# A change to a kernel

A Trainium2 kernel in raw Bass. Each change is traced through the code before it is run; then its result is given, and at the end why.

## The inputs

From the reference program:

~~~python
D_MODEL = 1024
BATCH = 1
SEQ = 256
DEPTH = 1
PLE_DIM = 256
HEAD_DIM = 64
A_Q_HEADS = 8
A_KV_HEADS = 2
A_GROUP = A_Q_HEADS // A_KV_HEADS
A_WINDOW = 128
B_HEADS = 8
B_PATTERNS = ((128, 1), (512, 4), (2048, 16))
N_HEADS_TOTAL = A_Q_HEADS + B_HEADS
A_Q = A_Q_HEADS * HEAD_DIM
A_KV = A_KV_HEADS * HEAD_DIM
B_W = B_HEADS * HEAD_DIM
D_IN = A_Q + 2 * A_KV + 3 * B_W
D_MIX = A_Q + B_W
D_FF = 2816
NUM_BUCKETS = 32
MAX_DISTANCE = 2048
BLOCK = 128
EPS = 1e-6
NEG_INF = -1e30
DEPTH_2 = 2
CTX_LEN = 256
GRID_W = 64
N_HEADS = 8
N_KV_HEADS = 2
KV_GROUP = N_HEADS // N_KV_HEADS
HEAD_DIM_2 = 128
ATTN_WIDTH = N_HEADS * HEAD_DIM_2
KV_WIDTH = N_KV_HEADS * HEAD_DIM_2
ROPE_AXIS_DIM = HEAD_DIM_2 // 2
ROPE_THETA = 10000.0
Q_BLOCK = 128
HYENA_WIDTH = D_MODEL // 2
HYENA_PROJ = 3 * HYENA_WIDTH
SHORT_CONV = 3
FILTER_EMB = 33
FILTER_BANDS = (FILTER_EMB - 1) // 2
FILTER_HIDDEN = 64
FILTER_OUT_GAIN = 0.05
DECAY_TARGET = 1e-2
FAST_DECAY_PCT = 0.3
SLOW_DECAY_PCT = 1.5
def setup_inputs(seed=0):
    out = dict(first_inputs(seed))
    for name, value in second_inputs(seed + 1).items():
        if name != "x":
            out[name + "_2"] = value
    return out
def setup_inputs(seed=0):
    import zlib
    import numpy as np
    out = dict(_drawn_inputs(seed))
    spreads = {}
    factors = {'sinks': 8.0,
     'ffn2_post_g': 3.675,
     'ple_pre_g': 4.846,
     'ctx_2': 3.844,
     'b_mod_2': 4.042,
     'q_norm_2': 8.0,
     'k_norm_2': 8.0,
     'conv_b_2': 8.0,
     'filt_freq_2': 3.848}
    for name, (base, spread) in spreads.items():
        noise = np.random.default_rng([zlib.crc32(name.encode()), seed]).standard_normal(out[name].shape)
        drawn = base * np.exp(spread * noise) if base else spread * noise
        out[name] = jnp.asarray(drawn.astype(out[name].dtype))
    for name, factor in factors.items():
        out[name] = (out[name] * factor).astype(out[name].dtype)
    return out
~~~

## The kernel

This version passes the check below. Parts that the changes do not touch are left out, as marked.

~~~python
from contextlib import ExitStack
import numpy as np
import concourse.bass as bass
from concourse import mybir
F32 = mybir.dt.float32
F32R = mybir.dt.float32r
ALU = mybir.AluOpType
ACT = mybir.ActivationFunctionType
AX = mybir.AxisListType
P = 128
D = 1024
KT = D // P
TX = 256
TB = 2 * TX
DFF = 2816
FT = DFF // P
# ... lines 17 to 107 left out
FIRST, TOTAL = {}, 0
for _name, _n in STAGES:
    FIRST[_name] = TOTAL
# ... lines 111 to 128 left out
MODC = 24
# ... lines 130 to 141 left out
S_BANK = ((6, 7, 4, 3), (4, 5, 1, 3))
MAIN = MODC
# ... lines 144 to 154 stand in the diff
LATER_AT = 4
LATER_RING = 4
SUMMED = (11, 15, 20)
def mod_slot(t):
    if t < AT_ATTENTION:
        return 2
    if t < AT_BORDER:
# ... lines 162 to 182 stand in the diff
    return sum(m not in ROWED for m in range(n_norm + 1))
def roots_done(n_norm, t=0):
    return sum(2 if m in ROWED else 1 for m in range(n_norm)) + 1 + t
def recips_done(n_norm, t=0):
    return sum(2 if m in ROWED or m in ROW_BANK else 1 for m in range(n_norm)) + 1 + t
def split_parts(c):
    return c + 1 + sum(h <= c for h in SPLIT_HALVES)
# ... lines 190 to 195 left out
def steps(eng, stage, body, tail=0, least=3):
    n, c0 = CHUNKS[stage], FIRST[stage]
    head = least + (n - least - tail) % 3
    turns = (n - head - tail) // 3
    if turns < 2 or stage in ("ffn1_dn", "b1_in", "ffn2_dn"):
        head, turns, tail = n, 0, 0
    for j in range(head):
        body(None, j, c0 + j)
    if turns:
        with eng.Fori(0, turns) as i:
            for u in range(3):
                body(i, head + u, c0 + head + u)
    for j in range(n - tail, n):
        body(None, j, c0 + j)
def two_blocks_kernel(nc, d):
    with ExitStack() as ctx:
        sems = {}
        def S(name):
            if name not in sems:
                sems[name] = ctx.enter_context(nc.semaphore(name))
            return sems[name]
# ... lines 217 to 248 left out
        MRAW = [at(f"MRAW{i}", [P, 4, 512], off) for i, off in
                enumerate((A + 24 * K, A + 32 * K, A + 40 * K, 120 * K, 132 * K, 56 * K, 80 * K))]
        MROW = at("MROW", [P, 512], A + 24 * K)
        POOL_IN = [at("POOL_IN0", [P, 2, 2, 512], 96 * K), at("POOL_IN1", [P, 2, 2, 512], 112 * K)]
# ... lines 253 to 303 left out
        PAR = at("PAR", [P, 4, P], 202 * K)
        SEL = PAR[:, 3, 32:71]
# ... lines 306 to 321 left out
        PS = ctx.enter_context(nc.psum_tensor("PS", [P, 8, 512], F32))
# ... lines 323 to 326 left out
        def par(name, first=0, n=1):
# ... lines 328 to 366 left out
        def bank_free(eng, layer, q):
            before = max(c for c in range(q) if WIN_BANK[c] == WIN_BANK[q])
            if WIN[layer][before][0] == "hy":
                eng.wait_ge(S("hy_taps"), 24 * layer + 4 * HY_TURN[layer][before] + 4)
            else:
                eng.wait_ge(S("qkv_ev"), 6 * layer + sum(kind != "hy" for kind, _ in WIN[layer][:before + 1]))
# ... lines 373 to 384 left out
        def acc_ready(eng, stage, inst, m, n):
            banks = KT if n == TB else KT // 2
            b = m if n == TB else m // 2
            if b < banks - 1:
                eng.wait_ge(S("acc"), (0, 3, 6, 13)[inst] + b + 1)
            else:
                eng.wait_ge(S("pe_done"), FIRST[stage] + FT // 2)
# ... lines 392 to 403 left out
        def pooled_raw(n):
            return MRAW[2][:, 2 * (n % 2):2 * (n % 2) + 2, :]
        def pooled_acc(n, v):
# ... lines 407 to 413 stand in the diff
            for n, (dst, name) in enumerate(((FW[layer][0], "filt_w1_2"), (FW[layer][1], "filt_w2_2"), (FW[layer][2], "filt_w3_2"),
                                             (FW4[layer], "filt_w4_2"))):
                for t in range(2):
                    rows = slice(FH * t, FH * t + (FE if n == 0 else FH))
                    eng.dma_start(dst[rows, :], d[name][layer]).then_inc(S(("filter", "late")[layer]), 16)
            eng.dma_start(HBR[layer][:, :], d["hyena_bias_2"][layer:layer + 1, :]).then_inc(S(("filter", "late")[layer]), 16)
            eng.dma_start(DEC[layer][:, :, :], d["decay"].rearrange("(t p) n -> p t n", p=P))\
               .then_inc(S(("filter", "late")[layer]), 16)
        def dft_table(eng, sem):
            eng.dma_start(DFT[:, :, :], d["dft"].rearrange("(t p) n -> p t n", p=P)).then_inc(S(sem), 16)
        def load_rows(eng, name):
# ... lines 425 to 429 left out
            for a in range(0, P, width):
                eng.dma_start(GS[row:row + rows, g, a:a + width], flat.rearrange("(r n) -> r n", n=width))\
# ... lines 432 to 434 left out
        def _(sp):
            def load(i, c, src, dst, half=lambda ap, t: ap[:, t * (ap.shape[1] // 2):(t + 1) * (ap.shape[1] // 2), :]):
                if c >= RING:
                    sp.wait_ge(S("lo_done"), lin(i, 3, lo_parts(c - RING)))
                if c < HALVED:
                    for part, sem in enumerate((f"raw{c}", f"raw_end{c}")):
                        ks = slice(KT // 2 * part, KT // 2 * part + KT // 2)
                        for t in range(2):
                            sp.dma_start(half(dst(RAW[:, c, :]), t)[:, ks, :], half(src, t)[:, ks, :]).then_inc(S(sem), 16)
                    return
                for t in range(2):
                    sp.dma_start(half(dst(RAW[:, c % RING, :]), t), half(src, t)).then_inc(S(f"raw{c % RING}"), 16)
            def cols(w, n_first, k=KT, width=2 * P):
                return w.rearrange("(k p) n -> p k n", p=P)[:, :, bass.ds(n_first, width)]
# ... lines 449 to 455 stand in the diff
                elif mod_slot(t) >= 3 and mod_turns(t) == 1:
                    sp.wait_ge(S("pe_done"), FIRST["b1_in"])
                    sp.wait_ge(S("bias_out"), 16)
                elif t == AT_BORDER:
                    sp.wait_ge(S("a_pv"), 4)
                if mod_before(t) is not None:
                    sp.wait_ge(S("mod_used"), mod_used_by(mod_before(t)))
                r, k = t // 8, t % 8
                src = d["w_mod_2"][0][P * k:P * k + P, 2048 * r:2048 * r + 2048]
                sp.dma_start(MRAW[mod_slot(t)][:, :, :], src.rearrange("p (b n) -> p b n", b=4)).then_inc(S(f"mod_raw{mod_slot(t)}"), 16)
            def later_load(i):
                if i == 0:
                    sp.wait_ge(S("late"), FILTER_LOADS + 48)
                elif i >= LATER_RING:
                    sp.wait_ge(S("mod_acc"), later_steps(i - LATER_RING))
                r, half, k = LATER[i]
                src = d["w_mod_2"][1][P * k:P * k + P, 2048 * r:2048 * r + 2048]
                sp.dma_start(LRAW[i % LATER_RING][:, :, :], src.rearrange("p (b n) -> p b n", b=4)[:, :, TX * half:TX * half + TX])\
                  .then_inc(S(f"mod_raw{i % LATER_RING}"), 16)
# ... lines 475 to 478 left out
            def gate_up(stage, w, layer=None):
                view = w.rearrange("(k p) (t n) -> p k t n", p=P, t=2)
                def body(i, j, c):
                    load(i, c, view[:, :, :, bass.ds(lin(i, 3 * P, j * P), P)],
                         lambda r: r.rearrange("p (k t n) -> p k t n", k=KT, t=2), lambda ap, t: ap[:, :, t, :])
                    if layer == 0 and i is None and j == 2:
                        for name in PAR_AT:
                            if PAR_AT[name][0] == 0 and name != FIRST_GAIN:
                                load_rows(sp, name)
                    if layer == 0 and i is None and j == 4:
                        sp.dma_start(PST[:, :, :], d["p"][0, 0].rearrange("(t p) n -> p t n", p=P)).then_inc(S("in_rows"), 16)
                        sp.dma_start(CS[:, :, :], d["ctx_2"][0].rearrange("(t p) n -> p t n", p=P)).then_inc(S("in_rows"), 16)
                    if layer == 1 and j == 0:
                        for t in range(AT_BORDER, MAIN):
                            mod_load(t)
                    if stage == "gu0":
                        later_loads(j - 4)
                if layer is None and stage != "gu0":
                    steps(sp, stage, body)
                else:
                    for j in range(FT):
                        body(None, j, FIRST[stage] + j)
            def down(stage, w):
# ... lines 502 to 508 stand in the diff
                    if stage == "dn0" and i is None and j == FT // 2 - 2:
                        sp.wait_ge(S("h"), FT * 3)
                        sp.dma_start(HFK[:, :, :], tap_rows).then_inc(S("tables"), 16)
                        sp.dma_start(DFTK[:, :, :], d["dft"].rearrange("(t p) n -> p t n", p=P)[:, :, TX:TB]).then_inc(S("tables"), 16)
                steps(sp, stage, body, tail=2)
            def plain(stage, w, first=0):
# ... lines 515 to 521 stand in the diff
                        sp.wait_ge(S("pe_done"), FIRST["ple_proj"])
                        dft_table(sp, "dft")
                steps(sp, stage, body)
# ... lines 525 to 582 left out
        def _(pool):
# ... lines 584 to 594 left out
            def add_squares(count, n_norm):
                pool.wait_ge(S("n_sq"), squares_before(n_norm + 1))
                for r, w in enumerate((4, 2, 1)):
                    if r:
                        pool.wait_ge(S("n_pre"), 3 * count + r)
                    pool.tensor_tensor(SQ1[:, 0:w, :], SQ1[:, 0:w, :], SQ1[:, w:2 * w, :], ALU.add).then_inc(S("n_pre"), 1)
# ... lines 601 to 613 stand in the diff
                src = bass.AP(tensor=bias_rows.tensor, offset=8 * b * 384, ap=[[1, P], [384, 8], [1, TX]])
                pool.dma_start(BIAS[b][:, :, :], src).then_inc(S("bias_out"), 16)
            def tap_weights(layer):
                pool.wait_ge(S(("filter", "late")[layer]), FILTER_LOADS)
                for r, op in enumerate((ALU.add, ALU.subtract)):
                    pool.tensor_tensor(FWS[layer][:, r, :], FW4[layer][:, 0:HW], FW4[layer][:, HW:2 * HW], op).then_inc(S("f_w"), 1)
            def x_update(u, ks=range(KT)):
                for k in ks:
                    pool.wait_ge(S("xt"), KT * (u // 2) + k + 1)
                    pool.tensor_tensor(X[:, k, 0:TX], X[:, k, 0:TX], TU[:, k, :], ALU.add).then_inc(S("xu"), 1)
# ... lines 624 to 631 left out
            for g in range(4):
                pool.wait_ge(S("a_rs"), g + 1)
                block = SB0[g][:, :, :]
# ... lines 635 to 640 stand in the diff
            for layer in range(2):
                if layer == 1:
                    ctx_over_rms(2)
                pool.wait_ge(S("hy_v"), HT * (layer + 1))
                for g in range(GROUPS[layer]):
                    front = HY[:, 8:12, TX * g:TX * g + P]
                    back = HY[:, 8:12, TX * g + P:TX * g + TX][:, :, ::-1]
                    for r, op in enumerate((ALU.add, ALU.subtract)):
# ... lines 649 to 666 left out
        def _(act):
# ... lines 668 to 675 left out
            def split_h(i, inst, stage, j, hb, shi, n):
                act.wait_ge(S("h"), lin(i, 6, FT * inst + 2 * j + 2))
                if j >= RING:
                    act.wait_ge(S("pe_done"), lin(i, 3, FIRST[stage] + j - RING + 1))
                act.activation(shi[:, j % RING, :, 0:n], hb[:, bass.ds(lin(i, 6, 2 * j), 2), 0:n], ACT.Copy)\
                   .then_inc(S("hs_hi"), 1)
            def first_hidden(inst, hb, shi, n):
# ... lines 683 to 688 stand in the diff
                    act.activation(CSQ[:, k:k + 4, :], X[:, k:k + 4, TX:TB], ACT.Square).then_inc(S("xmc"), 4)
# ... lines 690 to 692 left out
            def context_his(ks):
                for k in ks:
# ... lines 695 to 704 stand in the diff
                act.activation(HA[layer][:, l, :], FU[layer][:, 1, :], ACT.Sin).then_inc(S("f_h"), 1)
            def down(stage, inst, hb, shi, n):
                def body(i, j, c):
                    if inst < 2 and j == FT // 2 - 1:
                        root_table()
# ... lines 710 to 717 stand in the diff
                        context_squares()
                    if inst == 1 and j == 4:
                        context_std()
                    if inst == 1 and j in (7, 8):
                        context_his(range(4 * (j - 7), 4 * (j - 7) + 4))
                    if inst == 1 and j in (4, 6, 8):
                        filter_sine(0, j // 2 - 2)
                    if inst == 3 and i is None and j == 2:
                        stream_rows()
                steps(act, stage, body, tail=2)
# ... lines 728 to 749 left out
            def gained(name, ready):
                for k in range(KT):
                    ready(k)
# ... lines 753 to 773 stand in the diff
                    if inst or j >= RING:
                        act.wait_ge(S("h"), lin(i, 3, FT * inst + j - RING + 1))
                    act.activation(GU[:, j % RING, :, :], ringw(j)[:, :, TX:TB], ACT.Copy).then_inc(S("gu_lo"), 1)
                def body(i, j, c):
                    if i is None and j == FT - 1:
                        first_hidden(inst, HB1, SHI1, TX)
                    if i is None and j == 0:
                        split_w(i, c + AHEAD)
                        if inst == 0:
                            stream_squares()
                    if i is not None or j != 1:
                        low_part(i, j, c)
                        if i is not None or j < FT - 1:
                            split_w(i, c + AHEAD + 1)
                    if i is None and j == 0:
                        low_part(i, 1, c + 1)
                        split_w(i, c + AHEAD + 2)
                        norm_std(pre, 2)
                    act.wait_ge(S("gu"), lin(i, 3, FT * inst + j + 1))
                    act.activation(GU[:, j % RING, 0, :], GU[:, j % RING, 0, :], ACT.Silu).then_inc(S("sil"), 1)
                    if inst == 0 and i is None and j == 2:
                        act.wait_ge(S("par_ev"), 3)
                        act.wait_ge(S("const"), 2)
                        for v, name in enumerate(("c_2", "c_ctx_2")):
                            act.activation(SC[:, 4:].rearrange("p (k n) -> p k n", n=32)[:, :, v], par(name, 0, 8), ACT.Silu)\
                               .then_inc(S("sc"), 1)
# ... lines 800 to 816 stand in the diff
                act.wait_ge(S("act_lo"), 2 * b + 2)
# ... lines 818 to 846 left out
            for inst, (pre, post) in enumerate(((0, 1), (4, 5))):
# ... lines 848 to 907 left out
                act.wait_ge(S("mod_used"), mod_used_by(AT_BORDER - 1))
# ... lines 909 to 978 left out
            for layer in range(2):
# ... lines 980 to 1187 left out
                def silus2(i, j, c):
                    if i is None and j == FT - 1:
                        if layer == 0:
                            act.wait_ge(S("mod_acc"), later_steps(len(LATER) - 1))
# ... lines 1192 to 1230 left out
        def _(dve):
# ... lines 1232 to 1263 left out
            def context_los(ks):
                for k in ks:
                    dve.wait_ge(S("ctx_hi"), k + 1)
                    dve.scalar_tensor_tensor(out=ALO2[:, k, 1, :], in0=CX[:, k, :], scalar=MOD[:, 0, k, 1:2],
                                             in1=AHI2[:, k, 1, :].bitcast(F32), op0=ALU.add, op1=ALU.subtract)                       .then_inc(S("ctx_lo"), 1)
# ... lines 1269 to 1275 left out
            def later_sums(j):
                for i in range(3 * (j - LATER_AT), 3 * (j - LATER_AT) + 3):
                    if not 0 <= i < len(LATER):
                        continue
# ... lines 1280 to 1286 stand in the diff
                            dve.tensor_scalar(LACC[a][:, :, :], raw, col, None, ALU.mult).then_inc(S("mod_acc"), 1)
                            continue
                        dve.wait_ge(S("mod_acc"), later_steps(i - 2) - len(later_accs(i - 2)) + v + 1)
                        dve.scalar_tensor_tensor(out=LACC[a][:, :, :], in0=raw, scalar=col, in1=LACC[a][:, :, :],
                                                 op0=ALU.mult, op1=ALU.add).then_inc(S("mod_acc"), 1)
            def gain_columns(layer, w):
                first, name = ((8, "norm_mix_2"), (32, "norm_ffn_2"))[w]
                dve.scalar_tensor_tensor(out=GM[:, layer, w, :, :], in0=MOD[:, layer, first:first + 8, :], scalar=1.0,
                                         in1=over_tokens(par(name, 8 * layer, 8), 2), op0=ALU.add, op1=ALU.mult)
            def network(layer, l):
# ... lines 1297 to 1300 left out
                for t in range(2):
                    rows = slice(FH * t, FH * t + FH)
                    dve.tensor_scalar(FU[layer][rows, 0, :], PS[rows, 7 - t, 0:P], PAR[rows, 3, row:row + 1],
                                      PAR[rows, 3, fr:fr + 1], ALU.add, ALU.mult).then_inc(S("f_arg"), 1)
# ... lines 1305 to 1308 left out
                dve.tensor_scalar(FU[layer][:, 2, :], FU[layer][:, 1, :], -MAGIC, None, ALU.add).then_inc(S("f_arg"), 1)
                dve.wait_ge(S("f_arg"), a0 + 4)
                dve.scalar_tensor_tensor(out=FU[layer][:, 3, :], in0=FU[layer][:, 2, :], scalar=-TWO_PI_HI, in1=FU[layer][:, 0, :],
                                         op0=ALU.mult, op1=ALU.add).then_inc(S("f_arg"), 1)
                dve.wait_ge(S("f_arg"), a0 + 5)
                dve.scalar_tensor_tensor(out=FU[layer][:, 0, :], in0=FU[layer][:, 2, :], scalar=-TWO_PI_LO, in1=FU[layer][:, 3, :],
                                         op0=ALU.mult, op1=ALU.add).then_inc(S("f_arg"), 1)
                dve.wait_ge(S("f_arg"), a0 + 6)
                dve.tensor_scalar(FU[layer][:, 1, :], FU[layer][:, 0, :], PI_IN, -PI_IN, ALU.min, ALU.max).then_inc(S("f_arg"), 1)
            def decay(layer, r):
# ... lines 1319 to 1321 left out
                if r == 1:
                    row = HF[layer][0:1, 0, 0, :]
                    dve.wait_ge(S("f_dec"), 6 * layer + 3)
                    dve.tensor_tensor(row, HF[layer][0:1, 0, 0, :], HF[layer][0:1, 0, 1, :], ALU.add).then_inc(S("f_dec"), 1)
# ... lines 1326 to 1328 left out
            def down(stage, inst, hb, shi, slo, n):
                def body(i, j, c):
                    if inst != 2 or i is not None or j < FT // 2 - 1:
                        split_w(i, c + AHEAD)
                    if i is not None or j + AHEAD < FT // 2:
                        split_h(i, inst, j + AHEAD, hb, shi, slo, n)
                    if inst == 1 and j in (3, 5, 7):
                        network(0, j // 2 - 1)
                    if inst == 1 and j >= 9:
                        decay(0, j - 9)
                    if inst == 1 and i is None and j == 2:
                        mod_columns()
                    if inst == 1 and j == 4:
                        dve.wait_ge(S("mod_ev"), MAIN // 4)
                        gain_columns(0, 0)
                        gain_columns(0, 1)
                        dve.wait_ge(S("n_rtc"), 1)
                        dve.reciprocal(CROOT, CROOT).then_inc(S("n_rt2"), 1)
                    if inst == 1 and j in (6, 7):
                        context_scaled(range(4 * (j - 6), 4 * (j - 6) + 4))
                    if inst == 1 and j in (8, 9):
                        context_los(range(4 * (j - 8), 4 * (j - 8) + 4))
                steps(dve, stage, body, tail=2)
            def norm_row(n_norm, t, between=None):
                dve.wait_ge(S("n_std"), roots_done(n_norm))
                if n_norm in ROW_BANK:
# ... lines 1355 to 1364 left out
                    if n_norm in COPIED:
                        dve.tensor_copy(RT[:, 0:TX], PS[:, ROW_BANK[n_norm], 0:TX]).then_inc(S("n_copy"), 1)
                        dve.wait_ge(S("n_copy"), COPIED.index(n_norm) + 1)
# ... lines 1368 to 1417 left out
            def later_parameters():
                dve.wait_ge(S("tr_par"), 2)
                for n, g in enumerate((0, 2, 1, 3)):
                    first = KT if g == 0 else 0
                    dve.tensor_copy(PAR[:, g, first:PAR_USED[g]], PS[:, 7, n * P + first:n * P + PAR_USED[g]]).then_inc(S("par_ev"), 1)
# ... lines 1423 to 1444 left out
            for inst, (pre, post) in enumerate(((0, 1), (4, 5))):
                f = f"ffn{inst + 1}"
                def both_parts(i, j):
                    dve.wait_ge(S("gu_lo"), lin(i, 3, FT * inst + j + 1))
                    dve.tensor_tensor(GU[:, j % RING, :, :], ringw(j)[:, :, 0:TX], GU[:, j % RING, :, :], ALU.add).then_inc(S("gu_sum"), 1)
# ... lines 1450 to 1644 left out
            for layer in range(2):
# ... lines 1646 to 1674 left out
                def tapped(q, m0):
                    n = HY_TURN[layer][q]
                    dve.wait_ge(S("hy_mid"), 12 * layer + 2 * n + 2)
                    for t in range(2):
                        m, turn = m0 + t, 24 * layer + 4 * n + 2 * t
# ... lines 1680 to 1859 left out
                def mix(i, m):
# ... lines 1861 to 1883 left out
                    dve.tensor_tensor(mg, mg, SG[:, 1, :, 0:nt], ALU.add).then_inc(S("merge"), 1)
# ... lines 1885 to 1892 left out
                def gated_update(src, m, gate, sem):
                    for v in range(nt // TX):
                        g = slice(TX * v, TX * v + TX)
                        dve.scalar_tensor_tensor(out=X[:, m, g], in0=src[:, g], scalar=MOD[:, layer, gate + m, v:v + 1],
                                                 in1=X[:, m, g], op0=ALU.mult, op1=ALU.add).then_inc(S(sem), 1)
# ... lines 1898 to 1925 left out
                def unnormed(j):
# ... lines 1927 to 1933 left out
                    dve.scalar_tensor_tensor(out=HB2[:, j, 0:TX], in0=SIL[:, j, TX:TB], scalar=STD[:, 17 + 2 * j:18 + 2 * j],
# ... lines 1935 to 1944 stand in the diff
                        return
                    split_w(i, c + AHEAD)
                    if layer == 1:
                        dve.wait_ge(S("gu_lo"), lin(i, 3, 2 * FT + j + 1 - UNNORMED))
                        both = SIL[:, j % RING, :].rearrange("p (t n) -> p t n", t=2)
                        dve.tensor_tensor(both, ringw(j)[:, :, 0:TX], both, ALU.add).then_inc(S("gu_sum"), 1)
# ... lines 1951 to 1960 left out
                else:
                    steps(dve, f"gu{layer}", hidden2, tail=1)
# ... lines 1963 to 1976 left out
            for t in range(2):
                for f in range(2):
# ... lines 1979 to 1986 left out
                    dve.tensor_tensor(y, y, XROWS[:, t, cols], ALU.add).then_inc(S("xd"), 1)
                    dve.wait_ge(S("xd"), 2 * KT + 2 * q + 2)
                    dve.tensor_tensor(OUTS[:, t, cols], y, FINAL_ROW[:, cols], ALU.mult).then_inc(S("yf"), 1)
                    if f == 0:
                        dve.wait_ge(S("n_sq"), squares_before(12) + q + 1)
                        dve.tensor_scalar(STD[:, 4 + t:5 + t], STD[:, q:q + 1], 1.0 / D, EPS, ALU.mult, ALU.add).then_inc(S("n_rt2"), 1)
            final_root(1)
        @block.tensor
        def _(pe):
# ... lines 1996 to 2090 left out
            def by_halves(c, outs, hi, lo, x_lo, ctx_lo):
                chunk_ready(None, c)
                for half, (sem, before) in enumerate((x_lo, ctx_lo)):
# ... lines 2094 to 2129 left out
            def down(stage, inst, shi, slo):
                def body(i, j, c):
                    chunk_ready(i, c)
                    pe.wait_ge(S("hs_lo"), lin(i, 3, FT // 2 * inst + j + 1))
                    end = i is None and j == FT // 2 - 1
                    begin = i is None and j == 0
                    for m in (2, 3, 6, 4, 5, 7, 0, 1) if begin else range(KT):
                        if begin and m in (0, 2, 4):
                            pe.wait_ge(S("h"), FT * (inst + 1) - (0, 0, 2, 0, 1)[m])
                        if begin and m == 7:
                            pe.wait_ge(S("mod_ev"), 12)
                        for kk in range(2):
                            last = product(acc(m, TB), *weights(c, m, kk, D), shi[:, j % RING, kk, 0:TB],
                                           slo[:, j % RING, kk, 0:TB], begin and kk == 0, end and kk == 1, shared=True)
                        if end:
                            last.then_inc(S("acc" if m < KT - 1 else "pe_done"), 1)
                    if not end:
                        last.then_inc(S("pe_done"), 1)
# ... lines 2148 to 2175 left out
            def down_rows(stage, inst, shi, slo):
# ... lines 2177 to 2186 left out
                def body(i, j, c):
                    two = inst == 3
                    if two and i is None and j == FT // 2 - 2:
                        return
                    end = i is None and j == FT // 2 - 1
                    if two and end:
                        chunk_ready(None, c - 1)
                        pe.wait_ge(S("hs_lo"), FT // 2 * inst + j)
                    chunk_ready(i, c)
                    pe.wait_ge(S("hs_lo"), lin(i, 3, FT // 2 * inst + j + 1))
                    for t in range(2):
                        if two and i is None and j == 0 and t == 1:
                            pe.wait_ge(S("h"), FT * 4 - 2)
                        for f in range(2):
                            if two and end:
                                row_product(j - 1, c - 1, t, f, False, False)
                            last = row_product(j, c, t, f, i is None and j == 0, end)
                            if end and (two or (t, f) != (1, 1)):
                                last.then_inc(S("acc"), 1)
                    if not (two and end):
                        last.then_inc(S("pe_done"), 1)
                    among_downs(inst, i, j)
                steps(pe, stage, body, tail=2)
            def spare(bank, count):
# ... lines 2211 to 2217 stand in the diff
            def later_rows(part):
                last_load = 16 * part + 15
                pe.wait_ge(S("mod_acc"), later_steps(last_load))
                for i in (last_load - 1, last_load):
                    r, half, _ = LATER[i]
                    for v, a in enumerate(later_accs(i)):
                        x = 2 * r + v
                        for b in range(4):
# ... lines 2226 to 2237 stand in the diff
                for t in ts:
                    r, k = t // 8, t % 8
                    at = 4 + 32 * k - 2 * r
# ... lines 2241 to 2247 stand in the diff
                for k in range(KT):
# ... lines 2249 to 2252 left out
            def context_rows():
                pe.wait_ge(S("n_rt2"), 3)
                pe.wait_ge(S("mod_ev"), MAIN // 4)
# ... lines 2256 to 2327 left out
            for inst, (pre, post) in enumerate(((0, 1), (4, 5))):
                f = f"ffn{inst + 1}"
                def gate_up(i, j, c):
                    first = i is None and j == 0
                    if first and inst == 0:
# ... lines 2333 to 2337 left out
                    by_pairs(i, c, ringw(j), AHL1, ready=wait_k("act_lo", 3 * KT * inst) if first else None, next_out=ringw(j + 1),
                             behind=BEHIND if inst == 1 and first else (), begun=len(BEHIND) if inst == 1 and i is None and j == 1 else 0)
# ... lines 2340 to 2347 left out
                            context(j // 2 - 2)
# ... lines 2349 to 2359 stand in the diff
                        pe.wait_ge(S("zt"), 2 * (j - 6) + 1)
# ... lines 2361 to 2363 left out
                               behind=BEHIND if j == 0 else (), begun=len(BEHIND) if j == 1 else 0)
# ... lines 2365 to 2371 stand in the diff
                        pe.wait_ge(S("a_sb"), 8 * (g if g == 3 else 1))
# ... lines 2373 to 2418 left out
                    last.then_inc(S("a_pv"), 1)
# ... lines 2420 to 2447 stand in the diff
                        pe.wait_ge(S("f_ev"), j - RING + 1)
                    out = ring1(j)
                    by_columns(None, FIRST["b1_out"] + j, [out[:, 0, :], out[:, 1, :]], AHI1, ALO1, TX,
                               ready=wait_k("act_lo", 2 * KT) if j == 0 else None)
                modulation(AT_BORDER)
                norm_sums(3, 2, SQ1)
                modulation(AT_BORDER + 1)
                norm_rows(3)
                modulation(*range(AT_BORDER + 2, MAIN))
            pe.wait_ge(S("p_lo"), 1)
            pe.wait_ge(S("gu"), 2 * FT)
            pe.wait_ge(S("mod_ev"), MAIN // 4)
# ... lines 2460 to 2516 left out
            for layer in range(2):
                nt = TB if layer == 0 else TX
                if layer == 0:
                    first = FIRST["win0"], [win_out(0, 0)[:, t, :] for t in range(2)], AHI2, ALO2
# ... lines 2521 to 2569 left out
                def turned(g):
                    ud0 = 2 * sum(GROUPS[:layer])
                    pe.wait_ge(S("y_ud"), ud0 + 2 * g + 2)
                    if g:
                        pe.wait_ge(S("y_vt"), sum(GROUPS[:layer]) + g)
# ... lines 2575 to 2578 left out
                def forward(y):
                    h, g = y % 2, y // 2
                    if y == 0:
                        pe.wait_ge(S("y_vt"), sum(GROUPS[:layer + 1]))
# ... lines 2583 to 2839 left out
~~~

## The check

Each version is built for the chip and then run in the instruction-level simulator with its race detector on. The run must end, and the outputs must be finite and agree with the reference within bounds. A version can fail by a data race, a semaphore race, a deadlock, NaN or inf, wrong values, a read of memory that it has not written, or a refusal by the build. The simulator fills memory that was never written with NaN and refuses most reads of bytes that still belong to an earlier tile.

## Change 1, to the kernel above

~~~diff
--- before.py
+++ after.py
@@ -144,11 +144,13 @@
 POOLED = 8
 POOLED_UNITS = 2 * POOLED
 POOLED_ADDS = 2 * (POOLED_UNITS - 2)
-POOLED_AT = (9, 10, 12, 13, 15, 16, 18, 19, 20, FT, FT + 1, FT + 2, FT + 3, FT + 5, FT + 6, FT + 7)
+POOLED_AT = ((9, 10, 12, 13, 15, 16, 18, 19, 20, FT, FT + 1, FT + 2, FT + 3, FT + 5, FT + 6, FT + 7),
+             (2, 3, 4, 6, 7, 8, 10, 11, 12, 14, 15, 16, 17, 18, 19, 20))
+TURNED = 2 * POOLED
 HALVED = 2
 SPLIT_HALVES = (0, 1, 2, FIRST["b1_in"] + 1, FIRST["ple_gate"])
-AT_ATTENTION = POOLED + 1
-AT_BORDER = AT_ATTENTION + 10
+AT_ATTENTION = TURNED + 1
+AT_BORDER = AT_ATTENTION + 2
 BEHIND = (1, 3, 5)
 BEHIND_WIN = (0, 2, 4, 6)
 LATER = [(w % 2, ph, w // 2) for ph in range(2) for w in range(16)] + [(2, w % 2, w // 2) for w in range(16)]
@@ -162,21 +164,22 @@
         return 3 + (t - AT_ATTENTION) % 4
     return t - AT_BORDER
 def mod_used_by(t):
-    return 2 + t - POOLED
+    return 2 + t - TURNED
 def later_turn(i):
-    return mod_turns(MAIN - 1, i % LATER_RING) + i // LATER_RING + 1
+    return mod_turns(MAIN - 1, i % LATER_RING) + (POOLED if i % LATER_RING < 2 else 0) + i // LATER_RING + 1
 def later_accs(i):
     r, half, _ = LATER[i]
     if i >= 32:
         return (half,)
     return (3 * half, 3 * half + 1) if r == 0 else (3 * half + 2,)
 def later_steps(i):
-    return POOLED_ADDS + sum(len(later_accs(n)) for n in range(i + 1))
+    return 2 * POOLED_ADDS + sum(len(later_accs(n)) for n in range(i + 1))
+MAIN_USED = mod_used_by(MAIN - 1) + 1
 def mod_turns(t, slot=None):
     slot = mod_slot(t) if slot is None else slot
-    return (POOLED if slot < 2 else 0) + sum(mod_slot(u) == slot for u in range(POOLED, t + 1))
+    return (POOLED if slot < 2 else 0) + sum(mod_slot(u) == slot for u in range(TURNED, t + 1))
 def mod_before(t):
-    return max((u for u in range(POOLED, t) if mod_slot(u) == mod_slot(t)), default=None)
+    return max((u for u in range(TURNED, t) if mod_slot(u) == mod_slot(t)), default=None)
 def squares_before(n_norm):
     return sum(4 if m in ROWED else KT for m in range(n_norm))
 def sums_done(n_norm):
@@ -407,7 +410,7 @@
             return MRAW[v][:, 2 * (n % 2):2 * (n % 2) + 2, :]
         def filter_tables(eng, layer):
             if layer == 0:
-                eng.wait_ge(S("mod_used"), mod_used_by(MAIN - 1))
+                eng.wait_ge(S("mod_used"), MAIN_USED)
             else:
                 eng.wait_ge(S("pe_done"), FIRST["mix0"])
             eng.dma_start(ZF[layer][:, :], d["zfeat"]).then_inc(S(("filter", "late")[layer]), 16)
@@ -449,7 +452,7 @@
             def by_k(k):
                 return lambda r: r.rearrange("p (k n) -> p k n", k=k)
             def mod_load(t):
-                if t == POOLED:
+                if t == TURNED:
                     sp.wait_ge(S("mod_used"), 1)
                 elif mod_slot(t) >= 5 and mod_turns(t) == 1:
                     sp.wait_ge(S("pe_done"), FIRST["b1_out"])
@@ -502,7 +505,7 @@
                 view = w.rearrange("(k p) n -> p k n", p=P)
                 def body(i, j, c):
                     load(i, c, view[:, bass.ds(lin(i, 6, 2 * j), 2), :], by_k(2))
-                    if stage == "ffn2_dn" and j == 0:
+                    if stage == "ffn2_dn" and j == 2:
                         filter_tables(sp, 0)
                     if stage == "dn0" and i is None and j < 2:
                         later_loads(FT + j - 4)
@@ -515,7 +518,7 @@
                 def body(i, j, c):
                     load(i, c, cols(w, lin(i, 6 * P, first + 2 * P * j)), by_k(KT))
                     if stage == "b1_in" and i is None and j == 3:
-                        mod_load(POOLED)
+                        mod_load(TURNED)
                     if stage == "b1_out" and j < 2:
                         mod_load(AT_ATTENTION + j)
                     if stage == "ple_gate" and j == 2:
@@ -601,13 +604,16 @@
             add_squares(0, 0)
             pool.wait_ge(S("ext_ev"), 1)
             pool.dma_start(bias_rows, EXT[:, :]).then_inc(S("bias_out"), 16)
-            for n in range(POOLED_UNITS):
-                for v in range(2):
-                    pool.wait_ge(S("mod_row"), 2 * n + v + 1)
-                    if n >= 2:
-                        if n >= 4:
-                            pool.wait_ge(S("mod_acc"), 2 * (n - 4) + v + 1)
-                        pool.tensor_tensor(pooled_acc(n, v), pooled_acc(n, v), POOL_IN[n % 2][:, v, :, :], ALU.add).then_inc(S("mod_acc"), 1)
+            def pooled_adds(r):
+                for n in range(POOLED_UNITS):
+                    for v in range(2):
+                        pool.wait_ge(S("mod_row"), 2 * POOLED_UNITS * r + 2 * n + v + 1)
+                        if n >= 2:
+                            if n >= 4:
+                                pool.wait_ge(S("mod_acc"), POOLED_ADDS * r + 2 * (n - 4) + v + 1)
+                            pool.tensor_tensor(pooled_acc(n, v), pooled_acc(n, v), POOL_IN[n % 2][:, v, :, :], ALU.add)\
+                                .then_inc(S("mod_acc"), 1)
+            pooled_adds(0)
             pool.wait_ge(S("mod_acc"), POOLED_ADDS)
             pool.wait_ge(S("bias_out"), 16)
             for b in range(2):
@@ -635,6 +641,7 @@
                 pool.tensor_tensor(block, block, over_tokens(RS[:, g % 2, 4:8], P), ALU.mult).then_inc(S("a_p0"), 1)
             x_update(1)
             add_squares(2, 4)
+            pooled_adds(1)
             tap_weights(0)
             add_squares(3, 6)
             x_update(3, [k for k in range(KT) if k not in X_SHARED])
@@ -683,6 +690,7 @@
                 for j in range(AHEAD):
                     split_h(None, inst, None, j, hb, shi, n)
             def context_squares():
+                act.wait_ge(S("mod_acc"), 2 * POOLED_ADDS)
                 act.wait_ge(S("c_ev"), 4)
                 act.wait_ge(S("a_pv"), 4)
                 for k in (0, 4):
@@ -695,10 +703,10 @@
                     act.wait_ge(S("xrc"), k + 1)
                     act.activation(AHI2[:, k, 1, :], CX[:, k, :], ACT.Identity, bias=MOD[:, 0, k, 1:2]).then_inc(S("ctx_hi"), 1)
             def mod_rows():
-                act.wait_ge(S("mod_used"), mod_used_by(MAIN - 1))
+                act.wait_ge(S("mod_used"), MAIN_USED)
                 act.activation(MROW[:, :], PS[:, 7, :], ACT.Copy).then_inc(S("mod_row"), 1)
             def later_rows():
-                act.wait_ge(S("mod_used"), mod_used_by(MAIN - 1) + 3)
+                act.wait_ge(S("mod_used"), MAIN_USED + 3)
                 act.activation(MROW1[:, :], PS[:, 6, :], ACT.Copy).then_inc(S("mod_row"), 1)
             def filter_sine(layer, l):
                 act.wait_ge(S("f_arg"), 7 * (3 * layer + l + 1))
@@ -710,8 +718,8 @@
                     split_w(i, c + AHEAD)
                     if i is not None or j + AHEAD < FT // 2:
                         split_h(i, inst, stage, j + AHEAD, hb, shi, n)
-                    if inst == 0 and FT + j in POOLED_AT:
-                        pooled_products(POOLED_AT.index(FT + j))
+                    if inst == 0 and FT + j in POOLED_AT[0]:
+                        pooled_products(0, POOLED_AT[0].index(FT + j))
                     if inst == 1 and i is None and j == 0:
                         mod_rows()
                     if inst == 1 and j == 1:
@@ -753,21 +761,23 @@
                     act.activation(AHI1[:, k, :], X[:, k, 0:TX], ACT.Identity, scale=par(name, k)).then_inc(S("act_hi"), 1)
                 for k in range(0, KT, 4):
                     act.activation(SQ1[:, k:k + 4, :], X[:, k:k + 4, 0:TX], ACT.Square).then_inc(S("n_sq"), 4)
-            def pooled_load(n):
+            def pooled_load(r, n):
                 k, half = n // 2, n % 2
-                src = d["w_mod_2"][0][P * k:P * k + P, 2 * TB * half:2 * TB * half + 2 * TB]
+                first = 4 * TB * r + 2 * TB * half
+                src = d["w_mod_2"][0][P * k:P * k + P, first:first + 2 * TB]
                 act.dma_start(pooled_raw(n), src.rearrange("p (b n) -> p b n", b=2)).then_inc(S(f"mod_raw{half}"), 16)
-            def pooled_products(n):
-                act.wait_ge(S(f"mod_raw{n % 2}"), 16 * (n // 2 + 1))
+            def pooled_products(r, n):
+                turns = n // 2 + 1 + (mod_turns(MAIN - 1, n % 2) if r else 0)
+                act.wait_ge(S(f"mod_raw{n % 2}"), 16 * turns)
                 for v in range(2):
                     if n >= 4:
-                        act.wait_ge(S("mod_acc"), 2 * (n - 4) + v + 1)
+                        act.wait_ge(S("mod_acc"), POOLED_ADDS * r + 2 * (n - 4) + v + 1)
                     at = 4 + 32 * (n // 2) + v
                     act.activation(pooled_acc(n, v) if n < 2 else POOL_IN[n % 2][:, v, :, :], pooled_raw(n), ACT.Identity,
                                    scale=SC[:, at:at + 1]).then_inc(S("mod_row"), 1)
                 if n + 2 < POOLED_UNITS:
-                    act.wait_ge(S("mod_row"), 2 * n + 2)
-                    pooled_load(n + 2)
+                    act.wait_ge(S("mod_row"), 2 * POOLED_UNITS * r + 2 * n + 2)
+                    pooled_load(r, n + 2)
             def silus1(stage, inst, pre):
                 def low_part(i, j, c):
                     act.wait_ge(S("pe_done"), lin(i, 3, c + 1))
@@ -800,17 +810,17 @@
                     if inst == 0 and i is None and j == 3:
                         act.wait_ge(S("p_ev"), 1)
                         act.activation(PHI[:, :, :], P32[:, :, :], ACT.Copy).then_inc(S("p_hi"), 1)
-                    if inst == 0 and j == 6:
-                        act.wait_ge(S("sc"), 2)
+                    if j == (6, 0)[inst]:
+                        if inst == 0:
+                            act.wait_ge(S("sc"), 2)
+                        else:
+                            act.wait_ge(S("mod_used"), mod_used_by(MAIN - 1))
                         for n in range(2):
-                            pooled_load(n)
-                    if inst == 0 and j in POOLED_AT:
-                        pooled_products(POOLED_AT.index(j))
-                if inst == 0:
-                    for j in range(FT):
-                        body(None, j, FIRST[stage] + j)
-                else:
-                    steps(act, stage, body, tail=1, least=6)
+                            pooled_load(inst, n)
+                    if j in POOLED_AT[inst]:
+                        pooled_products(inst, POOLED_AT[inst].index(j))
+                for j in range(FT):
+                    body(None, j, FIRST[stage] + j)
             act.dma_start(IDENT[:, :], d["ident"]).then_inc(S("in_x"), 16)
             act.dma_start(GS[0:KT, 0, :], d[FIRST_GAIN].rearrange("a n -> (a n)").rearrange("(r n) -> r n", n=P)).then_inc(S("in_x"), 16)
             def x_out(b):
@@ -1280,7 +1290,7 @@
                     k = LATER[i][2]
                     dve.wait_ge(S(f"mod_raw{i % LATER_RING}"), 16 * later_turn(i))
                     if i == 32:
-                        dve.wait_ge(S("mod_used"), mod_used_by(MAIN - 1) + 1)
+                        dve.wait_ge(S("mod_used"), MAIN_USED + 1)
                     for v, a in enumerate(later_accs(i)):
                         raw, col = LRAW[i % LATER_RING][:, :, :], SC[:, 4 + 32 * k + v:4 + 32 * k + v + 1]
                         if k == 0:
@@ -1935,10 +1945,10 @@
                                              in1=SIL[:, j, 0:TX], op0=ALU.add, op1=ALU.mult).then_inc(S("h"), 1)
                 def hidden2(i, j, c):
                     if layer == 0 and j == 16:
-                        dve.wait_ge(S("mod_used"), mod_used_by(MAIN - 1) + 2)
+                        dve.wait_ge(S("mod_used"), MAIN_USED + 2)
                     if i is None and j == FT - 1:
                         if layer == 0:
-                            dve.wait_ge(S("mod_used"), mod_used_by(MAIN - 1) + 3)
+                            dve.wait_ge(S("mod_used"), MAIN_USED + 3)
                         first_hidden(inst, HB2, SHI2, SLO2, nt)
                     if layer == 1 and i is None and j < UNNORMED:
                         unnormed(j)
@@ -2211,7 +2221,7 @@
                 for _ in range(count):
                     pe.matmul(PS[:, bank, 0:TX], IDENT[:, :], ONES[:, :].unsqueeze(1).broadcast_to([P, 2, P]), start=True, stop=True)
             def mod_turn(turn=1, bank=5, rows=MROW):
-                pe.wait_ge(S("mod_row"), 2 * POOLED_UNITS + turn)
+                pe.wait_ge(S("mod_row"), 4 * POOLED_UNITS + turn)
                 for q in range(4):
                     last = pe.transpose(PS[:, bank, q * P:q * P + P], rows[:, q * P:q * P + P], IDENT[:, :])
                 last.then_inc(S("mod_tr"), 1)
@@ -2226,12 +2236,13 @@
                             last = pe.matmul(PS[32 * b:32 * b + 32, 6, TX * half:TX * half + TX], SEL[:, 7 - x:39 - x], LACC[a][:, b, :],
                                              start=part == 0 and x == 0, stop=r == 2, skip_group_check=True)
                 last.then_inc(S("mod_used"), 1)
-            def pooled_rows():
+            def pooled_rows(r):
                 pe.wait_ge(S("c_ev"), 4)
-                pe.wait_ge(S("mod_acc"), POOLED_ADDS)
+                pe.wait_ge(S("mod_acc"), POOLED_ADDS * (r + 1))
                 for v in range(2):
+                    x = 2 * r + v
                     for b in range(4):
-                        last = pe.matmul(PS[32 * b:32 * b + 32, 7, :], SEL[:, 7 - v:39 - v], MRAW[v][:, b, :], start=v == 0, stop=False,
+                        last = pe.matmul(PS[32 * b:32 * b + 32, 7, :], SEL[:, 7 - x:39 - x], MRAW[v][:, b, :], start=x == 0, stop=x == 3,
                                          skip_group_check=True)
                 last.then_inc(S("mod_used"), 1)
             def modulation(*ts):
@@ -2241,7 +2252,7 @@
                     pe.wait_ge(S(f"mod_raw{mod_slot(t)}"), 16 * mod_turns(t))
                     for b in range(4):
                         last = pe.matmul(PS[32 * b:32 * b + 32, 7, :], SC[:, at:at + 32], MRAW[mod_slot(t)][:, b, :],
-                                         start=False, stop=t == MAIN - 1, skip_group_check=True)
+                                         start=False, stop=False, skip_group_check=True)
                     last.then_inc(S("mod_used"), 1)
             def context_sums():
                 pe.wait_ge(S("xmc"), KT)
@@ -2349,11 +2360,13 @@
                 for j in range(FT):
                     gate_up(None, j, FIRST[f + "_gu"] + j)
                 pe.wait_ge(S("gu_sum"), FT * (inst + 1) - 1)
+                if inst == 1:
+                    pooled_rows(1)
                 down_rows(f + "_dn", inst, SHI1, SLO1)
                 rows_turned(inst, 0)
                 if inst == 1:
                     break
-                pooled_rows()
+                pooled_rows(0)
                 rows_turned(inst, 1)
                 def project(i, j, c):
                     if j >= 6:
@@ -2365,7 +2378,7 @@
                     if j == 2:
                         norm_sum_added(1, 2)
                 steps(pe, "b1_in", project)
-                modulation(POOLED)
+                modulation(TURNED)
                 def scores(g):
                     bank = SCORE_BANK[g]
                     if g >= 2:
@@ -2420,28 +2433,23 @@
                 pe.wait_ge(S("ks"), 32)
                 scores(0)
                 scores(1)
-                modulation(AT_ATTENTION + 0)
                 scores(2)
-                modulation(AT_ATTENTION + 1)
                 pe.wait_ge(S("a_sb"), 16)
                 for b in range(3):
                     for a in range(4 * b, min(4 * b + 4, 10)):
                         tile = 5 if a < 2 else 13 + a // 2
                         last = pe.transpose(PS[:, 3 + b, a % 4 * P:a % 4 * P + P], Z[:, tile, a % 2 * P:a % 2 * P + P], IDENT[:, :])
                     last.then_inc(S("vt_tr"), 1)
-                modulation(AT_ATTENTION + 2, AT_ATTENTION + 3)
                 scores(3)
-                modulation(AT_ATTENTION + 4)
+                modulation(AT_ATTENTION)
                 keys_first(0)
-                modulation(AT_ATTENTION + 5, AT_ATTENTION + 6)
+                modulation(AT_ATTENTION + 1)
                 keys_first(1)
                 mixed(0)
-                modulation(AT_ATTENTION + 7)
                 keys_first(2)
                 mixed(1)
                 keys_first(3)
                 mixed(2)
-                modulation(AT_ATTENTION + 8, AT_ATTENTION + 9)
                 mixed(3)
                 for j in range(4):
                     if j >= RING:
~~~

### Trace

1. The hunks in order:
- Constants: `POOLED_AT` becomes two tuples, `TURNED = 16`, `AT_ATTENTION = 17`, `AT_BORDER = 19`.
- Helpers: `mod_used_by`, `later_turn`, `later_steps`, `mod_turns`, `mod_before` are rebased; `MAIN_USED` is new.
- Sync queue: `filter_tables` waits for `MAIN_USED` and moves to ffn2_dn j == 2; `mod_load(TURNED)` replaces `mod_load(POOLED)`.
- Pool: `pooled_adds(r)` runs twice, the second time before `tap_weights(0)`.
- ACT: `context_squares` gains a `mod_acc` wait; `pooled_load` and `pooled_products` take r; `silus1` is unrolled for both insts and issues DMAs in ffn2 gate-up.
- DVE: waits on `mod_used` rebased.
- PE: `mod_turn` count, `pooled_rows(r)`, the stop flags in bank 7, and most attention `modulation` calls removed.

2. Coverage of the weight. t = 8r + k, MAIN = 24. Round 0 pools t 0..7, round 1 pools t 8..15, and `modulation` takes 16 (after b1_in), 17 and 18 (attention), and 19..23 (border). Each t is used once. `pooled_load(1, n)` reads columns from 2048 + 1024·half, width 1024, in rows P·k. That is the r = 1 stripe.

3. Row placement. `SC[:, at:at + 32]` with at = 4 + 32k − 2r puts the two columns at output rows 2r + v. `pooled_rows(r)` uses x = 2r + v with `SEL[:, 7 - x:39 - x]`. For x = 3 this is 4:36, inside the 39 columns. Round 0 fills rows 0,1, round 1 rows 2,3, and t 16..23 rows 4,5, with at = 0 for k = 0. No negative start occurs.

4. Does the bank 7 accumulation survive? The start flag is true only at x == 0, in `pooled_rows(0)`, on each quadrant b. The later matmuls have start False, so they add where bits are set. The Trainium skill's PSUM page says a first_mm clears bits of the whole bank and quadrant, so a foreign start in bank 7 before `pooled_rows(1)` would do harm. The passing sequence held the sum in bank 7 until `mod_rows`, in ffn2_dn j == 0, copied `PS[:, 7, :]`. The new matmuls come before `down_rows` and so inside that same span. The stop flag moves to x == 3, which is the last product issued.

5. `mod_used` values. `pooled_rows(0)` gives 1, t = 16 gives 2, 17 gives 3, 18 gives 4, and 19..23 give 5..9. `mod_used_by(16)` = 2 and `mod_used_by(23)` = 9. `pooled_rows(1)` gives 10 = `MAIN_USED`. The later rows give 11, 12, 13, matching `MAIN_USED + 1..3`. ACT's wait for `mod_used_by(AT_BORDER - 1)` is 4, which is t = 18.

6. Slots. t = 16 is slot 2, 17 and 18 are slots 3 and 4, and 19..23 are slots 0..4. `mod_before`: 19 and 20 have none, 21 has 16 (wait 2), 22 has 17 (wait 3), 23 has 18 (wait 4). Could load 19 overwrite the MRAW[0] accumulator early? It waits for `a_pv` 4, issued by PE after `pooled_rows(0)`; TensorE matmuls complete in program order. Load 20 follows the same wait on the queue. Slots 5 and 6 are no longer used.

7. `mod_raw` counts. mod_raw0 and mod_raw1 each get 8 loads in round 0, one border load (turn 9 = `mod_turns(20, 1)`), then 8 more. Round 1, n = 0 waits for 16·(1 + 9) = 160, and n = 15 for 16·17 = 272. Later i = 0 waits for turn 9 + 8 + 1 = 18. Slots 2 and 3 have 2 turns before and wait for 3 at first. Could two loads on one semaphore overlap? ACT issues the first round-1 load after `mod_used` 9, so the border load has landed; each next one follows the wait and product of its predecessor.

8. MRAW hazards in round 1. ACT waits for `mod_used` 9 before loading MRAW[2], last read by t = 21, and before writing MRAW[0], MRAW[1], read by t = 19 and 20. `pooled_load(r, n + 2)` waits for `mod_row` 32r + 2n + 2, which covers both reads of that half of MRAW[2]. `MROW` aliases MRAW[0] and is written after `MAIN_USED`, when `pooled_rows(1)` has read it.

9. Pool adds in round 1. n = 2, v = 0 waits for mod_row 32 + 5 = 37, past the accumulator write at 33. n = 4 waits for mod_acc 28 + 1, the add of n = 2. n = 15, v = 1 waits for mod_row 64 and mod_acc 28 + 24, and ends at 56. ACT rewrites `POOL_IN[n % 2]` at n = 4 only after that same add. `pooled_rows(1)` waits for 56. `mod_turn` waits for 64 + turn; `mod_rows` makes 65. `later_steps` starts from 56.

10. Who else owns the POOL_IN bytes (96K and 112K, 8 KiB each) in ffn2? The ffn buffers coexisted with them in ffn1. Attention buffers precede `mod_used` 9, which PE reaches after `a_pv`. The next visible writer, CSQ, now waits for `mod_acc` 56. The remaining placements are in omitted lines and cannot be checked; no printed line shows a conflict.

11. Pool order. Before `pooled_adds(1)` stands `add_squares(2, 4)`, whose squares belong to ffn2's pre-norm. After it, `tap_weights(0)` waits for the filter loads, which come only in ffn2_dn. Nothing visible in gate-up needs the Pool work behind it.

12. Is there a cycle through SP? At gate-up j = 20 ACT calls `split_w(i, c + AHEAD + 1)` before product 15. With AHEAD 2 (unprinted) that is ffn2_dn chunk 1. A `filter_tables` wait at j == 0 would stop SP before chunk 1, while `MAIN_USED` needs product 15. At j == 2 chunks 0..2 are already issued, so ACT proceeds, also for AHEAD 3. DVE's `c + AHEAD + 1` at j = 20 is no further. PE needs gate-up chunks and `gu_sum` 43 before `pooled_rows(1)`. No cycle follows.

13. `silus1` unrolled for inst 1. `POOLED_AT[1]` has 16 entries, 2 through 20, after loads at j = 0. `lin(None, ...)` is the form inst 0 already uses; first, second and last special cases test `i is None`, which holds. In round 0 entries ≥ 22 are served by `down`, tested with inst == 0.

14. Removed attention calls. Their loads t = 11..18 were issued on omitted lines; printed loads are 16 in b1_in j == 3, 17, 18 in b1_out j < 2 and 19..23 in gate-up. A surviving loop up to `AT_BORDER` would be empty. The removed calls carried only `mod_raw` waits for MRAW, so no score or bank ordering goes with them.

15. Weighing: every printed count, slot and row agrees, and the one likely deadlock is avoided by the j == 2 move. The riskiest new access is ACT's write to POOL_IN and MRAW in ffn2 gate-up, closed by the wait for `mod_used_by(MAIN - 1)` and, behind it, `context_squares`' wait for `2 * POOLED_ADDS`. An unseen buffer at 96K to 120K is the remaining risk. The forecast is a pass.

Verdict before the run: it passes the check (chance of passing: 80 in 100).

### Result

The version passed the check. It also gave the right result on a Trainium2 chip.

## Why change 1 passed

A near version deadlocked:

~~~text
DeadlockException: Deadlock detected!
simulate(): machine quiescent with 38 timeline(s) still parked — deadlock:
  Core 0: PL waits for ACT, ACT waits for SP, SP waits for PE, PE waits for PL.
  The program has branches, so an instruction said to be still to come may never run.
  Core 0: PL is stuck at I-1359 (EventSemaphore, just before kernel.py:614): mod_row (Sem139) is 62 and must be >= 63. ACT I-2284 (Activation, kerne
~~~

From that version to this one:

~~~diff
--- before.py
+++ after.py
@@ -506,5 +506,5 @@
                 def body(i, j, c):
                     load(i, c, view[:, bass.ds(lin(i, 6, 2 * j), 2), :], by_k(2))
-                    if stage == "ffn2_dn" and j == 0:
+                    if stage == "ffn2_dn" and j == 2:
                         filter_tables(sp, 0)
                     if stage == "dn0" and i is None and j < 2:
~~~

It holds because Sync issues the ffn2_dn weight chunks that ACT still needs before it blocks for the last pooled row. `filter_tables` waits for `MAIN_USED` = 10, which only `pooled_rows(1)` produces. That needs `mod_acc` 56, and the last Pool adds need ACT's product n = 15, run at gate-up j = 20. Earlier in that same body ACT calls `split_w(i, c + AHEAD + 1)`, which with AHEAD 2 is ffn2_dn chunk 1.

With the call at `j == 0`, Sync blocks after chunk 0. The message fits: Pool needs `mod_row` 63 = 32 + 2·15 + 1 and sees 62, the count after product 14 at j = 19. ACT waits for SP, SP for PE, PE for Pool. Of the pairs, the message names the semaphore only for Pool; the other three are likely the chunk's raw semaphore, `mod_used` and `mod_acc`. The count 62 also fits AHEAD 2: AHEAD 3 would likely have stopped ACT before product 14, at 60.

With `j == 2`, `load` for chunks 0, 1 and 2 precedes the wait, so ACT reaches product 15. The rule comes from the code's own waits: a queue blocks in program order, so nothing the awaited event depends on may stand behind the wait. The chip run also gave the right result.

The trace in hindsight. Step 12 decided it: it found the loop Sync, PE, Pool, ACT and showed why `if stage == "ffn2_dn" and j == 2:` opens it. 

Recounted and true are `MAIN_USED` 10, `mod_raw` 160 and 272, later turn 18, `mod_row` 37 and 64, `mod_acc` 52 and 56, `gu_sum` 43.

Step 12 guessed AHEAD as unprinted; the near version's count of 62 supports 2. Steps 10 and 14 rested on left-out lines, about other owners of the POOL_IN bytes and about old loads. The simulator pass settles step 10's doubt for this program under its race detector. Step 15 ranked the buffers as riskiest, although the near version shows the Sync wait was the tighter place.

To carry over. When a change makes a semaphore's last increment depend on work spread late over another engine's loop, check every queue that waits for that increment: the loads which that loop prefetches must be issued before the wait, counted with the prefetch distance.
